# A change to a kernel

A Trainium2 kernel in Tile. Each change is traced through the code before it is run; then its result is given, and at the end why.

## The inputs

From the reference program:

~~~python
D_MODEL = 1024
BATCH = 1
SEQ = 2048
DEPTH = 1
DEC_BATCH = 1
DEC_SEQ = 64
PAST_LEN = 512
CHUNK = 64
D_PLE = 256
D_A = 1024
CONV_W = 3
H_B = 8
K_B = 128
V_B = 128
D_B = H_B * V_B
SPLIT_SIZES = (D_A, D_A, D_A, D_A, H_B * K_B, H_B * K_B, D_B, D_B, D_MODEL, D_MODEL)
N_IN = 4 * D_A + 2 * H_B * K_B + 2 * D_B + 2 * D_MODEL
EPS = 1e-6
QK_SCALE = K_B ** -0.5
kernel_name = 'hybrid_shortconv_hgrn2_stream_step'
_drawn_inputs = setup_inputs
def setup_inputs(seed: int = 0) -> dict:
    key = jax.random.key(seed)
    ks = jax.random.split(key, 20)
    nrm = jax.random.normal
    f32 = jnp.float32
    return {
        'x_prompt': nrm(ks[0], (BATCH, SEQ, D_MODEL), f32),
        'x_sample': nrm(ks[1], (DEC_BATCH, DEC_SEQ, D_MODEL), f32),
        'state_conv': nrm(ks[2], (DEPTH, DEC_BATCH, CONV_W - 1, D_A), f32),
        'state_hgrn': 0.5 * nrm(ks[3], (DEPTH, DEC_BATCH, H_B, K_B, V_B), f32),
        'p_prompt': nrm(ks[4], (DEPTH, BATCH, SEQ, D_PLE), f32),
        'p_sample': nrm(ks[5], (DEPTH, DEC_BATCH, DEC_SEQ, D_PLE), f32),
        'w_in': nrm(ks[6], (DEPTH, D_MODEL, N_IN), f32) * D_MODEL ** -0.5,
        'conv_w': nrm(ks[7], (DEPTH, CONV_W, D_A), f32) * CONV_W ** -0.5,
        'lb_raw': 0.1 * nrm(ks[8], (DEPTH + 1, H_B * K_B), f32),
        'g_pre': 1.0 + 0.05 * nrm(ks[9], (DEPTH, D_MODEL), f32),
        'g_onorm': 1.0 + 0.05 * nrm(ks[10], (DEPTH, D_B), f32),
        'w_a_out': nrm(ks[11], (DEPTH, D_A, D_MODEL), f32) * D_A ** -0.5,
        'w_b_out': nrm(ks[12], (DEPTH, D_B, D_MODEL), f32) * D_B ** -0.5,
        'w_o': nrm(ks[13], (DEPTH, D_MODEL, D_MODEL), f32) * D_MODEL ** -0.5,
        'g_post': 1.0 + 0.05 * nrm(ks[14], (DEPTH, D_MODEL), f32),
        'g_ple': 1.0 + 0.05 * nrm(ks[15], (DEPTH, D_MODEL), f32),
        'w_ple_gate': nrm(ks[16], (DEPTH, D_MODEL, D_MODEL), f32) * D_MODEL ** -0.5,
        'w_ple_proj': nrm(ks[17], (DEPTH, D_PLE, D_MODEL), f32) * D_PLE ** -0.5,
    }
def setup_inputs(seed=0):
    import zlib
    import numpy as np
    out = dict(_drawn_inputs(seed))
    spreads = {}
    factors = {'g_ple': 8.0}
    for name, (base, spread) in spreads.items():
        noise = np.random.default_rng([zlib.crc32(name.encode()), seed]).standard_normal(out[name].shape)
        drawn = base * np.exp(spread * noise) if base else spread * noise
        out[name] = __import__('jax').numpy.asarray(drawn.astype(out[name].dtype))
    for name, factor in factors.items():
        out[name] = (out[name] * factor).astype(out[name].dtype)
    return out
~~~

## The kernel

This version passes the check below. Parts that the changes do not touch are left out, as marked.

~~~python
from contextlib import ExitStack, nullcontext
from functools import partial
from itertools import zip_longest
import concourse.bass as bass
import concourse.tile as tile
from concourse import mybir
from concourse.masks import make_identity
from concourse._compat import with_exitstack
F32 = mybir.dt.float32
F32R = mybir.dt.float32r
I32 = mybir.dt.int32
AF = mybir.ActivationFunctionType
ALU = mybir.AluOpType
PSUM = bass.MemoryType.PSUM
DRAM = bass.MemoryType.DRAM
P = 128
D = 1024
KB = D // P
KH = KB // 2
NH = 8
CH = 64
SEQ = 2048
DEC = 64
TOK = SEQ + DEC
PLE = 256
EPS = 1e-6
# ... lines 27 to 37 stand in the diff
STEPS_AT += (36, 37, 40, 41, 42, 43, 49, 53)
STEPS_AT += (57, 58, 65, 67, 68, 69, 70, 76)
# ... lines 40 to 49 stand in the diff
                    groups.append(dict(off=o, len=min(2 * CH, b - o), sample=sample, first=t0 + o == 0, end=o + 2 * CH >= b))
# ... lines 51 to 58 stand in the diff
    ("c", "S3", "T3", True, False),
    ("d", "S1", "T1", True, False),
# ... lines 61 to 83 left out
):
    nc = tc.nc
    V, A, G, T, SP = nc.vector, nc.scalar, nc.gpsimd, nc.tensor, nc.sync
    blocks = plan()
    NPART = max(len(b["parts"]) for b in blocks)
    const = ctx.enter_context(tc.tile_pool(name="const", bufs=1))
    wp = ctx.enter_context(tc.tile_pool(name="wp", bufs=4))
    ring = ctx.enter_context(tc.tile_pool(name="ring", bufs=RING))
    small = ctx.enter_context(tc.tile_pool(name="small", bufs=4))
    dram = ctx.enter_context(tc.tile_pool(name="dram", bufs=1, space=DRAM))
    psg = ctx.enter_context(tc.tile_pool(name="psg", bufs=5, space=PSUM))
    psa = ctx.enter_context(tc.tile_pool(name="psa", bufs=3, space=PSUM))
    uid = [0]
# ... lines 97 to 113 stand in the diff
    V.memset(ones, 1.0)
    mhalf = const.tile([P, 1], F32, tag="mhalf", name="mhalf")
    V.memset(mhalf, -0.5)
    vec = const.tile([P, 9, KB], F32, tag="vec", name="vec")
# ... lines 118 to 126 stand in the diff
    lb0, lb1 = vec[:, 7, :], vec[:, 8, :]
    hist_p = const.tile([P, KB, 2], F32, tag="histp", name="hist_p")
# ... lines 129 to 132 left out
    def constants():
# ... lines 134 to 154 left out
        V.tensor_tensor(lb, lb, tmp, ALU.mult)
        V.tensor_scalar(omlb, lb, -1.0, 1.0, ALU.mult, ALU.add)
        V.tensor_scalar(nomlb, lb, 1.0, -1.0, ALU.mult, ALU.add)
# ... lines 158 to 164 stand in the diff
        raw = wp.tile([P, 4, P], F32, tag="raw", name=nm("raw"), bufs=5)
        SP.dma_start(raw, src)
        return raw
# ... lines 168 to 172 left out
        return wp.tile([P, 4, P], F32R, tag="lo", name=nm("lo"))
    def sum_tile(dt=F32):
        return wp.tile([P, 4, P], dt, tag="s", name=nm("s"), bufs=3)
    def split_w(raw, key=None, queue=SP):
        hi = wp.tile([P, 4, P], F32R, tag="hi", name=nm("hi"), bufs=5)
# ... lines 178 to 182 left out
        lo = wp.tile([P, 4, P], F32R, tag="lo", name=nm("lo"))
# ... lines 184 to 189 left out
        parts = []
# ... lines 191 to 196 left out
    last, hooks, copies, adds = [None], [], [None], [None]
# ... lines 198 to 219 left out
        for i, _ in enumerate(gen):
# ... lines 221 to 233 left out
        queue = SP if first else G
# ... lines 235 to 270 left out
        nxt = load(*groups[0])
# ... lines 272 to 291 left out
                yield
# ... lines 293 to 302 stand in the diff
                add = partial(T.matmul, ps[bank], skip_group_check=not start)
                add(hi[:, k, :], xhi, start=start and k == 0, stop=False)
                add(hi[:, k, :], xlo, start=False, stop=False)
# ... lines 306 to 310 left out
        for n, (bank, _, _, _, stop) in enumerate(PRODUCTS):
# ... lines 312 to 318 stand in the diff
                if n == 2 and mid is not None:
                    mid(copied.ins)
# ... lines 321 to 325 left out
            elif n == 5:
                sink(1, 0, u2, ps["c"])
                adds[0] = V.tensor_tensor(got[1], got[1], got[2], ALU.add).ins
                sink(1, 1, u2, got[1])
            elif n == 6:
# ... lines 331 to 341 stand in the diff
        if y is None:
            A.copy(dst, x)
        else:
            V.tensor_tensor(dst, x, y, ALU.add)
    def plain_group(i1, i2, hs, sink, raws=None, between=None):
        w, ps = {}, {}
        def split_of(c, h):
            key = ((i1, i2)[c], h)
            raw = raws[c, h] if raws else load_raw(w_blk[key])
# ... lines 351 to 355 left out
        def add(c, ks):
# ... lines 357 to 365 stand in the diff
        if between:
# ... lines 367 to 373 left out
        for c in range(2):
            if not between:
                with placed():
                    add(c, range(KB))
# ... lines 378 to 391 stand in the diff
            return narrow(t)
        return narrow(dict(B11=b11, B21=b21, T3=b12, T4=b21, T1=b11, B22=b22)[name])
    def in_turn(stages, operand):
        todo = [(st, n) for st in stages for n in range(7)]
# ... lines 396 to 400 left out
        for i, (st, n) in enumerate(todo):
            if n == 0:
                st["mid"], st["bank"] = [], {}
            xs = made.pop(i)
            for g in range(KH):
                i1, i2 = st["idx"] + g, st["idx"] + KH + g
                with tc.high_priority():
# ... lines 408 to 414 stand in the diff
                    xhi, xlo = xs[k]
                    add(hi[:, k, :], xhi, start=start and k == 0, stop=False)
                    add(hi[:, k, :], xlo, start=False, stop=False)
                    last[0] = add(lo[:, k, :], xhi, start=False, stop=k == KH - 1).ins
# ... lines 419 to 425 stand in the diff
                if n == 1:
                    st["sink"](g, 0, 0, ps, None)
                elif n == 2:
                    adds[0] = V.tensor_tensor(u2, u2, ps, ALU.add).ins
                elif n == 3:
                    with tc.high_priority():
                        copies[0] = A.copy(p7, ps).ins
# ... lines 433 to 439 stand in the diff
                    st["sink"](g, 1, 1, u2, p7)
                elif n == 6:
                    st["sink"](g, 0, 1, u2, ps)
# ... lines 443 to 446 left out
    def mm3(ps, w, act, k, c, ks=range(KB)):
        hi, lo = w[k // 4]
        xhi, xlo = act[k]
        T.matmul(ps, hi[:, k % 4, :], xhi[:, c], start=k == ks[0], stop=False)
        T.matmul(ps, hi[:, k % 4, :], xlo[:, c], start=False, stop=False)
        last[0] = T.matmul(ps, lo[:, k % 4, :], xhi[:, c], start=False, stop=k == ks[-1]).ins
    def cols_of(s):
        return slice(s["off"], s["off"] + s["n"])
    def gemm(idx, act, segs, anew=False):
# ... lines 456 to 462 stand in the diff
            hook()
# ... lines 464 to 470 stand in the diff
                for row, w in zip(pss, ws):
                    for ps, s in zip(row, segs):
# ... lines 473 to 479 left out
    def tiles_of(n):
        return [(i, min(i * P, n - P)) for i in range((n + P - 1) // P)]
    def rstd_of(ms_ap, out_ap, scale, start=0):
        scaled = V.tensor_scalar(out_ap, ms_ap, scale, EPS, ALU.mult, ALU.add).ins
        shape = [out_ap.shape[0], out_ap.shape[1]]
        G.tensor_tensor(out_ap, out_ap, mhalf[start : start + shape[0], :].to_broadcast(shape), ALU.pow)
        return scaled
    def cols_tile(n):
        return small.tile([P, (n + P - 1) // P], F32, tag=f"cols{n}", name=nm("cols"))
    def spread(cols, n):
        pb = ps_attn()
        with placed():
# ... lines 492 to 501 stand in the diff
        cols = cols_tile(n)
        with placed():
            for i, o in tiles_of(n):
                T.matmul(pc[:, i : i + 1], acc[:, o : o + P], ones, start=True, stop=True)
        rstd_of(pc[:, : cols.shape[1]], cols, 1.0 / D)
        return cols
    def col_rstds(accs, n):
        nt = len(tiles_of(n))
        cols = small.tile([P, nt * len(accs)], F32, tag=f"colsum{len(accs)}", name=nm("colsum"))
        parts = [cols[:, i * nt : (i + 1) * nt] for i in range(len(accs))]
        for acc, part in zip(accs, parts):
# ... lines 513 to 519 left out
    def rms(acc, out, segs, copy=A.copy):
        cols = col_rstds([acc[:, cols_of(sg)] for sg in segs], segs[0]["n"])
        yield
        for sg, col in zip(segs, cols):
            copy(out[:, cols_of(sg)], spread(col, sg["n"]))
        yield
    def sum_squares(j, src, acc, n):
# ... lines 527 to 542 stand in the diff
            for cols, o, i in todo[n : n + 2]:
                xts = [rt(512), rt(512)]
                for q, xt in enumerate(xts):
                    G.dma_start(xt, x_tok[o : o + P, q * 512 : q * 512 + 512])
                nxt.append((cols, i, xts))
            for cols, i, xts in now:
# ... lines 549 to 553 left out
                rstd_of(sc[:, 0:1], cols[:, i : i + 1], 1.0 / D)
            yield
    def sums_of(hc, pair):
# ... lines 557 to 563 stand in the diff
        V.tensor_tensor(half(t, 1), b21, half(t, 0), ALU.subtract)
        return s, t
    def split_sums(hc, s, t):
# ... lines 567 to 581 stand in the diff
            pair = asked
            for x, k in zip(pair, (i, i + KH)):
# ... lines 584 to 590 stand in the diff
            yield
            V.tensor_tensor(half(t, 0), b22, half(s, 0), ALU.subtract)
            V.tensor_tensor(half(t, 1), b21, half(t, 0), ALU.subtract)
            yield
            for sums_, lower, upper in ((s, "T1", "T3"), (t, "T2", "T4")):
                hi, lo = split_rt(sums_)
                hc[lower].append((half(hi, 0), half(lo, 0)))
                hc[upper].append((half(hi, 1), half(lo, 1)))
                yield
            hi, lo = split_rt(pair[1])
            hc["B21"].append((half(hi, 0), half(lo, 0)))
            hc["B22"].append((half(hi, 1), half(lo, 1)))
            yield
            if i + 1 < KH:
                asked = [load(i + 1), load(i + 1 + KH)]
            yield
    summed = []
    def first_operands(hc, rs, xs, hs):
        ends, added = [], []
        for k in range(KB):
# ... lines 611 to 621 stand in the diff
                hc["B21"].append(hs[k][0])
                hc["B22"].append(hs[k][1])
# ... lines 624 to 632 left out
    def gate_sink(outs):
        def sink(c, h, x, y):
# ... lines 635 to 638 left out
            else:
                into(half(outs[1], h), x, y)
                if h == 1:
                    A.activation(outs[1], outs[1], AF.Sigmoid)
# ... lines 643 to 654 stand in the diff
    def path_a(bl, hc, a, first, extra, ready=None):
        for j in range(KB):
            next(extra, None)
# ... lines 658 to 673 stand in the diff
                    into(half(ct, h), x, y)
# ... lines 675 to 681 left out
            for (o, ln, _), q, hist in zip(bl["runs"], pos, hists):
                d = conv[:, o : o + ln]
                A.mul(d, u[:, q : q + ln], cw[0][:, j : j + 1])
# ... lines 685 to 691 stand in the diff
                else:
                    A.activation(half(z, h), whole(x, y), AF.Silu)
            if j == KB - 1 and ready is not None:
# ... lines 695 to 698 left out
            a.append(split_rt(conv) if first else conv)
    def chunks(t):
        return t.rearrange("p (c t) -> p c t", t=CH)
# ... lines 702 to 708 stand in the diff
            else:
                into(half(qe, h), x, y)
        if hs and hd == 0:
# ... lines 712 to 726 stand in the diff
                A.activation(eq, lg, AF.Exp)
                exps = A.activation(lg, lg, AF.Exp, scale=-1.0).ins
# ... lines 729 to 732 left out
            for g in bl["groups"]:
                if g["sample"]:
# ... lines 735 to 751 stand in the diff
            V.scalar_tensor_tensor(qe, qe, QK_SCALE, eq, ALU.mult, ALU.mult)
            V.tensor_tensor(chunks(qx), chunks(qe), f.unsqueeze(2).to_broadcast([P, nch, CH]), ALU.mult)
# ... lines 754 to 761 left out
        return dict(eq=eq, f=f, ka=ka, kb=kb, qe=qe, qx=qx, vt=vt, z=z, last=bl["last"], carry=None)
    def cols3(t, nt):
        return t[:, : nt * P].rearrange("p (g c) -> p g c", c=P)
    def head_attn(ip, gs, d, hd):
        nt, ln = len(gs), gs[0]["len"]
        o0, n = gs[0]["off"], nt * ln
        qe, z, att = d["qe"], d["z"], atts[ip]
# ... lines 769 to 775 left out
                return small.tile([P, 1, P], F32, tag="one", name=nm("one"), bufs=5)
# ... lines 777 to 783 left out
        with placed():
            for i, g in enumerate(gs):
                T.transpose(p_k[:, i * P : i * P + P], cols(d["kb"], g), ident)
            for i, g in enumerate(gs):
                T.transpose(p_v[:, i * P : i * P + P], cols(d["vt"], g), ident)
# ... lines 789 to 798 stand in the diff
        with placed():
            for i, g in enumerate(gs):
                o = g["off"]
                if not single and i % 2 == 0:
                    m = min(2, nt - i)
                    T.matmul(firsts(p_a, i * P, m), d["ka"][:, o // 2 : o // 2 + P], firsts(qe, o, m), start=True, stop=True)
                T.matmul(p_a[:, i * P + CH : i * P + P], cols(d["kb"], g), qe[:, o + ln - CH : o + ln], start=True, stop=True)
        pa3 = cols3(p_a, nt)
# ... lines 807 to 813 stand in the diff
        yield
        p_u = ps_attn()
# ... lines 816 to 870 left out
    def path_b(bl, hc, first, kept, fills, hs, extra):
        def step_of(gen, extra):
            next(gen)
# ... lines 874 to 880 stand in the diff
        for hd in range(NH):
            d = head_prep(bl, hc, hd, first, hs)
# ... lines 883 to 886 left out
            wait = 3 if first and hd == 0 else 0
            for i, before in enumerate((wait, 0, wait, 1)):
                hooks.extend([None] * before)
# ... lines 890 to 898 stand in the diff
            if held is not None:
                hi, lo = held[j]
            else:
                raw = wp.tile([P, 4, P], F32, tag="raw", name=nm("raw"), bufs=5)[:, :2, :]
                SP.dma_start(raw, w_ple[j])
                with tc.high_priority():
                    hi = wp.tile([P, 4, P], F32R, tag="hi", name=nm("hi"), bufs=5)[:, :2, :]
# ... lines 906 to 914 stand in the diff
                    last[0] = T.matmul(pp, lo[:, k, :], xhi[:, c], start=False, stop=k == 1).ins
                with tc.high_priority():
                    if shared and j < 4 and s is bl["segs"][1]:
                        V.tensor_copy(t[:, c], pp)
                    else:
                        copied = copies[0] = A.copy(t[:, c], pp).ins
# ... lines 921 to 927 stand in the diff
                    SP.dma_start(lows["p", j], lo.bitcast(F32))
            with behind_all((copied,) if hooks else ()):
# ... lines 930 to 936 stand in the diff
        return t
    def merge(bl, a, kept, extra, ops, ready):
        segs = bl["segs"]
        ob, m, mg, loaded = [], [], [], {}
# ... lines 941 to 945 left out
        for j, pss in enumerate(gemms(W_A, a, segs)):
# ... lines 947 to 959 left out
        for j, pss in enumerate(gemms(W_B, ob, segs)):
# ... lines 961 to 996 left out
    def out_in_turn(mg, xo, acc):
        xo.extend([None] * KB)
        begun = set()
# ... lines 1000 to 1022 stand in the diff
        copy = V.tensor_copy if bl["last"] else A.copy
        yield from rms(acc, rs, segs, copy)
# ... lines 1025 to 1031 left out
            yield
        yield from rms(acc2, rs2, segs, copy)
# ... lines 1034 to 1049 stand in the diff
    def final_gate(bl, segs, h2, kept, queue=G):
        def fetch(j):
            return [reload(kept[kind, j]) for kind in "xp"] if j < KB else None
        nxt = fetch(0)
# ... lines 1054 to 1070 stand in the diff
            for hi, lo in h2[-KH:]:
                split(lo.bitcast(F32), hi, lo)
            yield
    def gate_in_turn(bl, h2, xo, kept):
# ... lines 1075 to 1086 stand in the diff
            with behind_all(m for m in copies + adds if m is not None):
                for gen, n in todo:
                    run(gen, n)
# ... lines 1090 to 1095 stand in the diff
    with tc.high_priority():
        ph0 = load_p(blocks[0], SP)
        raws = [rt(4 * P).rearrange("p (j k c) -> p j k c", j=2, c=P) for _ in range(KH)]
        raws = [raw[:, j] for raw in raws for j in range(2)]
        xs, w1 = [], {}
        def ask_ple(*js):
            for j in js:
# ... lines 1103 to 1110 stand in the diff
        ask_ple(0, 1)
        ask_x(2)
# ... lines 1113 to 1122 left out
        def held_split(j):
            both = rt(4 * P, F32R).rearrange("p (h k c) -> p h k c", h=2, c=P)
# ... lines 1125 to 1139 stand in the diff
        return ends
    for n, ks in enumerate(((0,), (1, 2), (3, 4), (5,), (6,), (7,))):
# ... lines 1142 to 1144 left out
        with placed():
            run(first_ple, 1)
# ... lines 1147 to 1158 stand in the diff
    ops = first_operands(hc, rs, xs, hs)
    second_ple = ple(blocks[1], ph, kepts[1], held)
    with behind_all(done):
        run(ops, 2)
    def next_k():
# ... lines 1164 to 1170 stand in the diff
    run(second_ple)
    run(ops)
    constants()
    fills = gates(blocks[0], hc, kepts[0], True)
    for bi, bl in enumerate(blocks):
        first, kept = bi == 0, kepts[bi]
        segs = bl["segs"]
# ... lines 1178 to 1182 left out
        nxt = None if bl["last"] else blocks[bi + 1]
        cols, a_first = [], []
# ... lines 1185 to 1200 left out
        if first:
            next(sums_ahead)
# ... lines 1203 to 1209 stand in the diff
                counts[at] += 1
            spread_out((ops, counts))
        if first:
            rows1 = []
            mg = merge(bl, a, kept, sums_ahead, ops, lambda ts: rows1.extend(narrow(half(t, 0)) for t in ts))
# ... lines 1215 to 1240 left out
        if nxt:
# ... lines 1242 to 1246 left out
            if first:
                run(final_gate(bl, segs, h2, kept))
        else:
            plans = (0, 2, 1, 1, 0, 1, 2, 2, 2, 2), (1, 0, 1, 1, 2, 1, 2, 2, 1, 0, 1, 2, 2, 2, 2)
            spread_out((norms[1], plans[1]), (norms[0], plans[0]))
            raws = load_p(bl, G)
            for j, _ in enumerate(final_gate(blocks[bi - 1], segs, rows2, kepts[bi - 1], SP)):
                if j == 3:
                    ph = [split_rt(raw) for raw in raws]
            run(ple(bl, ph, kept))
            assert not hooks
            first_rows = [narrow(half(t, 0)) for t in h2[:KH]]
# ... lines 1259 to 1261 left out
def kernel(**inputs):
# ... lines 1263 to 1277 left out
    arrays = dict(
        x_tok=x,
        x_fm=x.T,
        p_fm=p.T,
# ... lines 1282 to 1284 left out
        hist0=i["state_conv"][0, 0].reshape(2, KB, P).transpose(2, 1, 0),
        s0=i["state_hgrn"][0, 0],
# ... lines 1287 to 1293 stand in the diff
        hybrid_step(tc, **args)
    r = run_bass_kernel_spmd(nc, [arrays], core_ids=[0]).results[0]
    y = np.ascontiguousarray(r["y_fm"].T)
    conv = [np.ascontiguousarray(r[k].transpose(2, 1, 0)).reshape(1, 1, 2, D) for k in ("conv_p", "conv_s")]
    st = [r[k].reshape(1, 1, NH, P, P) for k in ("hgrn_p", "hgrn_s")]
    xp = np.concatenate([y[:CUT], y[CUT + DEC :]], 0).reshape(1, SEQ, D)
    return xp, y[CUT : CUT + DEC].reshape(1, DEC, D), conv[0], st[0], conv[1], st[1]
~~~

## The check

Each version is built for the chip and then run in the instruction-level simulator with its race detector on. The run must end, and the outputs must be finite and agree with the reference within bounds. A version can fail by a data race, a semaphore race, a deadlock, NaN or inf, wrong values, a read of memory that it has not written, or a refusal by the build. The simulator fills memory that was never written with NaN and refuses most reads of bytes that still belong to an earlier tile. Tile gives a tile its slot at its first write; tiles of one tag take their slots in the order in which the code first writes them, while other ready work may be reordered; a deadlock over slots is found when the kernel is built. The race detector takes semaphore waits and drains, with what follows from them, as order. Queue order serves between TensorE's matmuls and transposes, except in the row-tile case below; on another engine it does not order a compute instruction's write after an earlier compute instruction's read, whatever the distance. It also counts as data races, when nothing orders them, two engines on one PSUM bank and 32-partition quadrant, reads included; two matmuls from different row tiles of one tiling mode into one bank and quadrant; and two Pool instructions in which different Q7 cores both read or both write the same 16 partitions, the cores being counted from each operand's start partition. A wait on an engine's compute instruction covers its earlier compute instructions. Most reads of SBUF or PSUM bytes last written under another tensor's name are refused, padding included.

## Change 1, to the kernel above

~~~diff
--- before.py
+++ after.py
@@ -27,11 +27,10 @@
 QK_SCALE = 128 ** -0.5
 VA, BA, CA, ZA, QQ, FF, IV, ZB, GA, GB = range(10)
 W_A, W_B, W_O, W_G = 80, 88, 96, 104
-CUT = 1344
-BN = 704
-HN = BN // 2
-NB = TOK // BN
-RING = 51
+SIZES = (768, 704, 640)
+CUT = 1408
+MAXN = max(SIZES)
+RING = 50
 HALVES = 9
 LEAD = 7
 STEPS_AT = (0, 8, 9, 10, 12, 13, 14, 15, 20)
@@ -40,10 +39,11 @@
 STEPS_AT += (80, 81, 82, 83)
 def plan():
     out = []
-    for t0 in range(0, TOK, BN):
+    for i, n in enumerate(SIZES):
+        t0 = sum(SIZES[:i])
         runs, groups = [], []
         for lo, hi, sample in ((0, CUT, False), (CUT, CUT + DEC, True), (CUT + DEC, TOK, False)):
-            a, b = max(lo, t0) - t0, min(hi, t0 + BN) - t0
+            a, b = max(lo, t0) - t0, min(hi, t0 + n) - t0
             if a < b:
                 runs.append((a, b - a, sample))
                 for o in range(a, b, 2 * CH):
@@ -51,8 +51,8 @@
         npair = sum(g["len"] == 2 * CH for g in groups)
         assert all(g["len"] == 2 * CH for g in groups[:npair])
         parts = [groups[i : min(i + 4, npair)] for i in range(0, npair, 4)] + [[g] for g in groups[npair:]]
-        halves = [dict(t0=t0 + o, off=o, n=HN) for o in (0, HN)]
-        out.append(dict(t0=t0, n=BN, runs=runs, npair=npair, parts=parts, groups=groups, segs=halves, last=t0 + BN == TOK))
+        halves = [dict(t0=t0 + o, off=o, n=n // 2) for o in (0, n // 2)]
+        out.append(dict(t0=t0, n=n, runs=runs, npair=npair, parts=parts, groups=groups, segs=halves, last=t0 + n == TOK))
     return out
 PRODUCTS = (
     ("a", "A11", "B11", True, False),
@@ -97,17 +97,18 @@
     def nm(s):
         uid[0] += 1
         return f"{s}_{uid[0]}"
-    def rt(n=BN, dt=F32):
-        t = ring.tile([P, BN + 4], dt, tag="r", name=nm("r"))
-        return t if n is None else t[:, :n]
-    def hf(n=HN):
-        return ring.tile([P, HN + 32], F32, tag="hf", name=nm("hf"), bufs=HALVES)[:, :n]
+    def rt(n=MAXN + 2, dt=F32):
+        return ring.tile([P, MAXN + 2], dt, tag="r", name=nm("r"))[:, :n]
+    def hf(n):
+        return ring.tile([P, MAXN // 2], F32, tag="hf", name=nm("hf"), bufs=HALVES)[:, :n]
+    def wide(x):
+        return x.shape[1]
     def ps_attn():
         return psa.tile([P, 512], F32, tag="pa", name=nm("pa"))
-    def ps_gemm():
-        return psg.tile([P, 512], F32, tag="pg", name=nm("pg"))[:, :HN]
-    def spill(kind, j):
-        return dram.tile([P, BN], F32, tag=f"{kind}{j}", name=nm(kind), bufs=2)
+    def ps_gemm(n):
+        return psg.tile([P, 512], F32, tag="pg", name=nm("pg"))[:, :n]
+    def spill(kind, j, n):
+        return dram.tile([P, MAXN], F32, tag=f"{kind}{j}", name=nm(kind), bufs=2)[:, :n]
     ident = const.tile([P, P], F32, tag="ident", name="ident")
     make_identity(nc, ident)
     ones = const.tile([P, 1], F32, tag="ones", name="ones")
@@ -118,9 +119,9 @@
     g_pre, g_on, g_post, g_ple = (vec[:, i, :] for i in range(4))
     cw = [vec[:, 4 + i, :] for i in range(3)]
     caus = const.tile([P, 2, P], I32, tag="caus", name="caus")
-    keep = const.tile([P, BN], F32, tag="keep", name="keep")
+    keep = const.tile([P, MAXN], F32, tag="keep", name="keep")
     atts = [
-        const.tile([P, max(len(b["parts"][i]) for b in blocks), P], F32, tag=f"att{i}", name=f"att{i}") for i in range(NPART)
+        const.tile([P, max(len(b["parts"][i]) for b in blocks if i < len(b["parts"])), P], F32, tag=f"att{i}", name=f"att{i}") for i in range(NPART)
     ]
     lbt = const.tile([P, 4, KB], F32, tag="lbt", name="lbt")
     lb, omlb, nomlb, tmp = (lbt[:, i, :] for i in range(4))
@@ -158,7 +159,7 @@
     def split(src, hi, lo):
         return A.copy(hi, src).ins, V.tensor_tensor(lo, src, hi.bitcast(F32), ALU.subtract).ins
     def split_rt(src):
-        hi, lo = rt(dt=F32R), rt(dt=F32R)
+        hi, lo = rt(wide(src), F32R), rt(wide(src), F32R)
         split(src, hi, lo)
         return hi, lo
     def load_raw(src):
@@ -293,10 +294,11 @@
     def sgroup(i1, i2, hc, sink, first, mid=None, by_k=False):
         w = combined(i1, i2, first)
         ps, got = {}, {}
+        hn = wide(hc["B11"][0][0])
         def product(n, ks):
             bank, block, operand, start, _ = PRODUCTS[n]
             if bank not in ps:
-                ps[bank] = ps_gemm()
+                ps[bank] = ps_gemm(hn)
             hi, lo = w[block]
             for k in ks:
                 xhi, xlo = hc[operand][k]
@@ -312,7 +314,7 @@
             if n >= 4 or not by_k:
                 product(n, range(KH))
             if not stop:
-                got[n] = hf()
+                got[n] = hf(hn)
                 with tc.high_priority():
                     copied = A.copy(got[n], ps[bank])
                 copies[0] = copied.ins
@@ -331,11 +333,12 @@
                 sink(0, 1, u2, ps["d"])
             hook()
     def half(t, h):
-        return t[:, h * HN : (h + 1) * HN]
+        n = wide(t) // 2
+        return t[:, h * n : (h + 1) * n]
     def whole(x, y):
         if y is None:
             return x
-        t = hf()
+        t = hf(wide(x))
         V.tensor_tensor(t, x, y, ALU.add)
         return t
     def into(dst, x, y):
@@ -357,9 +360,9 @@
             for k in ks:
                 hi, lo = w[c, k // KH]
                 for h in range(2):
+                    xhi, xlo = hs[k][h]
                     if (c, h) not in ps:
-                        ps[c, h] = ps_gemm()
-                    xhi, xlo = hs[k][h]
+                        ps[c, h] = ps_gemm(wide(xhi))
                     T.matmul(ps[c, h], hi[:, k % KH, :], xhi, start=k == 0, stop=False)
                     T.matmul(ps[c, h], hi[:, k % KH, :], xlo, start=False, stop=False)
                     last[0] = T.matmul(ps[c, h], lo[:, k % KH, :], xhi, start=False, stop=k == KB - 1).ins
@@ -378,14 +381,14 @@
             for h in range(2):
                 sink(c, h, ps[c, h], None)
     def narrow(src):
-        one = rt(dt=F32R)
+        one = rt(2 * wide(src), F32R)
         split(src, half(one, 0), half(one, 1))
         return half(one, 0), half(one, 1)
     def operand_of(raw, name, k):
         (b11, b12), (b21, b22) = ([half(raw[i], h) for h in range(2)] for i in (k, k + KH))
         if name == "T2":
             V.tensor_tensor(b11, b12, b11, ALU.subtract)
-            t = hf()
+            t = hf(wide(b11))
             V.tensor_tensor(t, b22, b11, ALU.subtract)
             V.tensor_tensor(b12, b22, b12, ALU.subtract)
             V.tensor_tensor(b21, b21, t, ALU.subtract)
@@ -408,7 +411,7 @@
                     hi, lo = kept_w(i1, i2, IN_TURN[n][0], IN_TURN[n][0] in st["anew"])
                 start = n in (0, 2, 3, 5)
                 if start:
-                    st["bank"][g] = ps_gemm()
+                    st["bank"][g] = ps_gemm(wide(xs[0][0]))
                 ps = st["bank"][g]
                 add = partial(T.matmul, ps, skip_group_check=not start)
                 for k in range(KH):
@@ -419,7 +422,7 @@
                 if n == 6:
                     prepare(i + 1, g)
                 if n == 0:
-                    st["mid"].append(rt())
+                    st["mid"].append(rt(2 * wide(ps)))
                     with tc.high_priority():
                         copies[0] = A.copy(half(st["mid"][g], 0), ps).ins
                 u2, p7 = half(st["mid"][g], 0), half(st["mid"][g], 1)
@@ -433,7 +436,7 @@
                 elif n == 4:
                     st["sink"](g, 1, 0, u2, ps)
                 elif n == 5:
-                    p5 = hf()
+                    p5 = hf(wide(ps))
                     with tc.high_priority():
                         copies[0] = A.copy(p5, ps).ins
                     adds[0] = V.tensor_tensor(p7, p7, p5, ALU.add).ins
@@ -456,7 +459,7 @@
         w = load_w(idx, anew)
         outs = []
         for s in segs:
-            ps = ps_gemm()
+            ps = ps_gemm(s["n"])
             for k in range(KB):
                 mm3(ps, w, act, k, cols_of(s))
             outs.append(ps)
@@ -464,7 +467,7 @@
         return outs
     def gemm_late(idxs, act, segs, late):
         ws = [load_w(i) for i in idxs]
-        pss = [[ps_gemm() for _ in segs] for _ in idxs]
+        pss = [[ps_gemm(s["n"]) for s in segs] for _ in idxs]
         ks = [k for k in range(KB) if k != late] + [late]
         for part in (ks[:-1], ks[-1:]):
             with placed() if len(part) == 1 else nullcontext():
@@ -492,10 +495,10 @@
             for i, o in tiles_of(n):
                 T.transpose(pb[:, o : o + P], cols[:, i : i + 1].to_broadcast([P, P]), ident)
         return pb[:, :n]
-    def spread_all(cols):
-        rs = rt()
+    def spread_all(cols, n):
+        rs = rt(n)
         for h in range(2):
-            A.copy(half(rs, h), spread(cols[h], HN))
+            A.copy(half(rs, h), spread(cols[h], n // 2))
         return rs
     def col_rstd(acc, n):
         pc = ps_attn()
@@ -527,16 +530,16 @@
         if j == 0:
             A.activation(acc, src, AF.Square)
         else:
-            sq = hf() if n == HN else rt(n)
+            sq = hf(n) if n <= MAXN // 2 else rt(n)
             A.activation(sq, src, AF.Square)
             V.tensor_tensor(acc, acc, sq, ALU.add)
     def load_x(bl, k):
-        t = rt()
-        G.dma_start(t, x_fm[k * P : (k + 1) * P, bl["t0"] : bl["t0"] + BN])
+        t = rt(bl["n"])
+        G.dma_start(t, x_fm[k * P : (k + 1) * P, bl["t0"] : bl["t0"] + bl["n"]])
         return t
     def row_rstd(bl, out):
-        out.extend(cols_tile(HN) for _ in bl["segs"])
-        todo = [(cols, s["t0"] + o, i) for cols, s in zip(out, bl["segs"]) for i, o in tiles_of(HN)]
+        out.extend(cols_tile(s["n"]) for s in bl["segs"])
+        todo = [(cols, s["t0"] + o, i) for cols, s in zip(out, bl["segs"]) for i, o in tiles_of(s["n"])]
         nxt = []
         for n in range(0, len(todo) + 2, 2):
             now, nxt = nxt, []
@@ -557,7 +560,7 @@
         return split_sums(hc, *add_sums(pair))
     def add_sums(pair):
         (b11, b12), (b21, b22) = ([half(x, h) for h in range(2)] for x in pair)
-        s, t = rt(), rt()
+        s, t = rt(wide(pair[0])), rt(wide(pair[0]))
         V.tensor_tensor(half(s, 0), b12, b11, ALU.subtract)
         V.tensor_tensor(half(s, 1), b22, b12, ALU.subtract)
         V.tensor_tensor(half(t, 0), b22, half(s, 0), ALU.subtract)
@@ -567,15 +570,15 @@
         hi, lo = split_rt(s)
         hc["T3"].append((half(hi, 1), half(lo, 1)))
         hc["T1"].append((half(hi, 0), half(lo, 0)))
-        hi, lo = rt(dt=F32R), rt(dt=F32R)
+        hi, lo = rt(wide(t), F32R), rt(wide(t), F32R)
         done = split(t, hi, lo)
         hc["T2"].append((half(hi, 0), half(lo, 0)))
         hc["T4"].append((half(hi, 1), half(lo, 1)))
         return done
     def scaled_x(xk, k, rs):
         return V.scalar_tensor_tensor(xk, xk, g_pre[:, k : k + 1], rs, ALU.mult, ALU.mult)
-    def operands_in_steps(hc, cols, load):
-        rs = spread_all(cols)
+    def operands_in_steps(hc, cols, load, n):
+        rs = spread_all(cols, n)
         asked = [load(0), load(KH)]
         yield
         for i in range(KH):
@@ -584,7 +587,7 @@
                 scaled_x(x, k, rs)
                 yield
             (b11, b12), (b21, b22) = ([half(x, h) for h in range(2)] for x in pair)
-            s, t = rt(), rt()
+            s, t = rt(n), rt(n)
             hc["B11"].append(narrow(b11))
             V.tensor_tensor(half(s, 0), b12, b11, ALU.subtract)
             V.tensor_tensor(half(s, 1), b22, b12, ALU.subtract)
@@ -611,11 +614,11 @@
             with behind_all(ends[k - 2][1:] if k >= 2 else ()):
                 scaled_x(xs[k], k, rs)
             if k < KH:
-                tiles = [rt(dt=F32R) for _ in range(2)]
+                tiles = [rt(wide(xs[k]), F32R) for _ in range(2)]
                 ends.append([split(half(xs[k], h), half(tiles[h], 0), half(tiles[h], 1)) for h in range(2)][-1])
                 hs.append([(half(one, 0), half(one, 1)) for one in tiles])
             else:
-                hi, lo = rt(dt=F32R), rt(dt=F32R)
+                hi, lo = rt(wide(xs[k]), F32R), rt(wide(xs[k]), F32R)
                 ends.append(split(xs[k], hi, lo))
                 hs.append([(half(hi, h), half(lo, h)) for h in range(2)])
                 hc["B11"].append(hs[k - KH][0])
@@ -643,12 +646,12 @@
         return sink
     def keep_gates(kept, kind, j, outs):
         for q, t in enumerate(outs):
-            kept[kind, j + q] = spill(f"g{kind}_", j + q)
+            kept[kind, j + q] = spill(f"g{kind}_", j + q, wide(t))
             G.dma_start(kept[kind, j + q], t)
     def gates(bl, hc, kept, first):
         groups = [(kind, j) for kind in (GA, GB) for j in range(0, KB, 2)]
         for kind, j in groups[: -1 if first else None]:
-            outs = [rt(), rt()]
+            outs = [rt(bl["n"]), rt(bl["n"])]
             sgroup(kind * 8 + j, kind * 8 + j + 1, hc, gate_sink(outs), first, by_k=(kind, j) == groups[0] and not first)
             keep_gates(kept, kind, j, outs)
             yield
@@ -658,16 +661,17 @@
             n = bl["n"]
             pos = [r[0] + 2 * i for i, r in enumerate(bl["runs"])]
             hists = [hist_s if r[2] else hist_p for r in bl["runs"]]
-            ct, u, conv = rt(), rt(None), rt()
+            ct, u, conv = rt(n), rt(), rt(n)
+            hn = n // 2
             for q, hist in zip(pos, hists):
                 G.tensor_copy(u[:, q : q + 2], hist[:, j, :])
             left = {}
             def times_u(h, v):
                 for (o, ln, _), q in zip(bl["runs"], pos):
-                    lo, hi = max(o, h * HN), min(o + ln, (h + 1) * HN)
+                    lo, hi = max(o, h * hn), min(o + ln, (h + 1) * hn)
                     if lo < hi:
                         V.tensor_tensor(
-                            u[:, q + 2 + lo - o : q + 2 + hi - o], v[:, lo - h * HN : hi - h * HN], ct[:, lo:hi], ALU.mult
+                            u[:, q + 2 + lo - o : q + 2 + hi - o], v[:, lo - h * hn : hi - h * hn], ct[:, lo:hi], ALU.mult
                         )
             def sink_u(c, h, x, y):
                 if c == 1:
@@ -685,7 +689,7 @@
                 for w in (1, 2):
                     V.scalar_tensor_tensor(d, u[:, q + w : q + w + ln], cw[w][:, j : j + 1], d, ALU.mult, ALU.add)
                 G.tensor_copy(hist[:, j, :], u[:, q + ln : q + ln + 2])
-            z, b = rt(), rt()
+            z, b = rt(n), rt(n)
             def sink_z(c, h, x, y):
                 if c == 1:
                     into(half(b, h), x, y)
@@ -702,7 +706,9 @@
     def head_prep(bl, hc, hd, first, hs):
         n, npair = bl["n"], bl["npair"]
         nch, np1 = n // CH, npair * P
-        sf, qe = rt(), rt()
+        two_n = npair // 2
+        np2 = two_n * 2 * P
+        sf, qe = rt(n), rt(n)
         def sink_f(c, h, x, y):
             if c == 0:
                 A.activation(half(sf, h), whole(x, y), AF.Sigmoid)
@@ -712,15 +718,18 @@
             plain_group(FF * 8, QQ * 8, hs, sink_f)
         else:
             sgroup(FF * 8 + hd, QQ * 8 + hd, hc, sink_f, first)
-        lg, b, eq = rt(), rt(), rt()
+        lg, b, eq = rt(n), rt(n), rt(n)
         A.activation(lg, sf, AF.Ln, bias=lb[:, hd : hd + 1], scale=omlb[:, hd : hd + 1])
         A.activation(sf, sf, AF.Identity, bias=omlb[:, hd : hd + 1], scale=nomlb[:, hd : hd + 1])
         V.tensor_tensor_scan(b, keep[:, :n], lg, 0.0, ALU.mult, ALU.add)
         ref = chunks(b)[:, :, CH // 2 - 1 : CH // 2]
         V.tensor_tensor(chunks(lg), chunks(b), ref.to_broadcast([P, nch, CH]), ALU.subtract)
-        qc = small.tile([P, 2, BN // CH], F32, tag="qc", name=nm("qc"))
+        qc = small.tile([P, 2, MAXN // CH], F32, tag="qc", name=nm("qc"))
         f, r = qc[:, 0, :nch], qc[:, 1, :nch]
-        ka, kb, qx, vt, z = hf(HN + 32), rt(), rt(), rt(), rt()
+        ka, kb, qx, vt, z = hf(MAXN // 2), rt(n), rt(n), rt(n), rt(n)
+        na = (nch + 1) // 2 * CH
+        if npair % 2 and na < np1 // 2 + CH:
+            G.memset(ka[:, na : np1 // 2 + CH], 0.0)
         def scaled(after):
             with tc.issue_after(after):
                 A.activation(r, ref.rearrange("p c o -> p (c o)"), AF.Exp)
@@ -735,17 +744,20 @@
                     c = g["off"] // CH
                     V.tensor_copy(f[:, c : c + 1], r[:, c : c + 1])
             f2 = f[:, 1 : 2 * npair : 2]
-            ka3 = ka[:, : (nch + 1) // 2 * CH].rearrange("p (g t) -> p g t", t=CH)
-            two = kb[:, : 4 * P].rearrange("p (c q t) -> p c q t", q=4, t=CH)
-            rest = kb[:, 4 * P : np1].rearrange("p (g c t) -> p g c t", c=2, t=CH)[:, :, 0, :]
+            ka3 = ka[:, :na].rearrange("p (g t) -> p g t", t=CH)
+            two = kb[:, :np2].rearrange("p (c q t) -> p c q t", q=4, t=CH)
             def pairs(x, at):
-                return x[:, : 4 * P].rearrange("p (c e h t) -> p c e h t", e=2, h=2, t=CH)[:, :, :, at, :]
+                return x[:, :np2].rearrange("p (c e h t) -> p c e h t", e=2, h=2, t=CH)[:, :, :, at, :]
             V.tensor_tensor(ka3, chunks(sf)[:, 0:nch:2, :], chunks(lg)[:, 0:nch:2, :], ALU.mult)
             V.tensor_tensor(two[:, :, 1:3, :], pairs(sf, 1), pairs(lg, 1), ALU.mult)
-            V.tensor_tensor(kb[:, 4 * P :], sf[:, 4 * P :], lg[:, 4 * P :], ALU.mult)
-            by = f2[:, :4].rearrange("p (c e) -> p c e", e=2).unsqueeze(3).to_broadcast([P, 2, 2, CH])
-            V.tensor_tensor(two[:, :, 0:4:3, :], ka3[:, :4, :].rearrange("p (c e) t -> p c e t", e=2), by, ALU.mult)
-            V.tensor_tensor(rest, ka3[:, 4:npair, :], f2[:, 4:npair].unsqueeze(2).to_broadcast([P, npair - 4, CH]), ALU.mult)
+            if np2 < n:
+                V.tensor_tensor(kb[:, np2:], sf[:, np2:], lg[:, np2:], ALU.mult)
+            by = f2[:, : 2 * two_n].rearrange("p (c e) -> p c e", e=2).unsqueeze(3).to_broadcast([P, two_n, 2, CH])
+            V.tensor_tensor(two[:, :, 0:4:3, :], ka3[:, : 2 * two_n, :].rearrange("p (c e) t -> p c e t", e=2), by, ALU.mult)
+            if npair % 2:
+                V.tensor_tensor(
+                    kb[:, np2 : np2 + CH], ka3[:, npair - 1, :], f2[:, npair - 1 : npair].to_broadcast([P, CH]), ALU.mult
+                )
         def queries():
             f1, f2 = f[:, 0 : 2 * npair : 2], f[:, 1 : 2 * npair : 2]
             V.tensor_tensor(f2, f2, f1, ALU.mult)
@@ -789,10 +801,10 @@
         kt, v = tile3(0), tile3(1)
         A.copy(kt[rows], cols3(p_k, nt)[rows])
         pv3 = cols3(p_v, nt)
-        if nt == 4:
-            A.copy(v[:, 0:4:2, :], pv3[:, 0:4:2, :])
-            A.copy(v[:CH, 1:4:2, :], pv3[CH:, 1:4:2, :])
-            A.copy(v[CH:, 1:4:2, :], pv3[:CH, 1:4:2, :])
+        if nt % 2 == 0:
+            A.copy(v[:, 0:nt:2, :], pv3[:, 0:nt:2, :])
+            A.copy(v[:CH, 1:nt:2, :], pv3[CH:, 1:nt:2, :])
+            A.copy(v[CH:, 1:nt:2, :], pv3[:CH, 1:nt:2, :])
         else:
             A.copy(v[rows], pv3[rows])
         p_a = ps_attn()
@@ -807,7 +819,7 @@
         if single:
             V.copy_predicated(att[CH:, :1, CH:], caus[CH:, :1, CH:], pa3[CH:, :, CH:])
         elif nt == 1:
-            V.copy_predicated(att, caus[:, :1], pa3)
+            V.copy_predicated(att[:, :1], caus[:, :1], pa3)
         else:
             att4, pa4 = (x.rearrange("p (c e) t -> p c e t", e=2) for x in (att[:, :nt], pa3))
             V.copy_predicated(att4, caus.unsqueeze(1).to_broadcast([P, nt // 2, 2, P]), pa4)
@@ -874,7 +886,7 @@
             if extra is not None:
                 piece(extra)
         def keep_z(hd, z):
-            kept["o", hd] = spill("o", hd)
+            kept["o", hd] = spill("o", hd, wide(z))
             G.dma_start(kept["o", hd], z)
         if extra is not None:
             next(extra)
@@ -890,9 +902,10 @@
                 hooks.extend(partial(step_of, g, extra if i == 0 else None) for g in attn)
             hooks.append(partial(keep_z, hd, d["z"]))
     def load_p(bl, queue):
-        raws = [rt(), rt()]
+        n = bl["n"]
+        raws = [rt(n), rt(n)]
         for k, raw in enumerate(raws):
-            queue.dma_start(raw, p_fm[k * P : (k + 1) * P, bl["t0"] : bl["t0"] + BN])
+            queue.dma_start(raw, p_fm[k * P : (k + 1) * P, bl["t0"] : bl["t0"] + n])
         return raws
     def ple(bl, ph, kept, held=None, shared=False):
         for j in range(KB):
@@ -906,9 +919,9 @@
                     lo = low_tile()[:, :2, :]
                     A.copy(hi, raw)
                     SP.dma_start(lo.bitcast(F32), lows["p", j])
-            t = rt()
+            t = rt(bl["n"])
             for s in bl["segs"]:
-                pp, c = ps_attn()[:, :HN], cols_of(s)
+                pp, c = ps_attn()[:, : s["n"]], cols_of(s)
                 for k, (xhi, xlo) in enumerate(ph):
                     T.matmul(pp, hi[:, k, :], xhi[:, c], start=k == 0, stop=False)
                     T.matmul(pp, hi[:, k, :], xlo[:, c], start=False, stop=False)
@@ -921,7 +934,7 @@
             if bl["last"]:
                 kept["p", j] = t
             else:
-                kept["p", j] = spill("p", j)
+                kept["p", j] = spill("p", j, wide(t))
                 G.dma_start(kept["p", j], t)
                 if not shared:
                     lows["p", j] = dram.tile([P, 2, P], F32, tag=f"lop{j}", name=nm("low"), bufs=1)
@@ -930,7 +943,7 @@
                 hook()
             yield
     def reload(d, pace=False):
-        t = rt()
+        t = rt(wide(d))
         dma = G.dma_start(t, d)
         if pace:
             paced(dma)
@@ -1000,23 +1013,23 @@
         def sink(g, c, h, x, y):
             j = g + c * KH
             if not acc:
-                acc.append(rt())
+                acc.append(rt(wide(mg[0])))
             if xo[j] is None:
-                xo[j] = rt()
+                xo[j] = rt(wide(mg[0]))
             v = half(xo[j], h)
             into(v, x, y)
-            sum_squares(int(h in begun), v, half(acc[0], h), HN)
+            sum_squares(int(h in begun), v, half(acc[0], h), wide(v))
             begun.add(h)
         return dict(idx=W_O, raw=mg, sink=sink, anew=())
     def final_norm(bl, segs, xo, acc, h2, kept, raw=False):
-        c = slice(segs[0]["off"], segs[-1]["off"] + HN)
-        n = len(segs) * HN
-        acc2, rs, rs2 = rt(), rt(), rt()
+        c = slice(segs[0]["off"], segs[-1]["off"] + segs[-1]["n"])
+        n = sum(sg["n"] for sg in segs)
+        acc2, rs, rs2 = rt(bl["n"]), rt(bl["n"]), rt(bl["n"])
         xks = []
         def fetch():
             j = len(xks)
             if j < KB:
-                xks.append(rt())
+                xks.append(rt(bl["n"]))
                 G.dma_start(xks[j][:, c], x_fm[j * P : (j + 1) * P, segs[0]["t0"] : segs[0]["t0"] + n])
         for _ in range(3 if bl["last"] else 4):
             fetch()
@@ -1034,16 +1047,16 @@
         for j in range(KB):
             xj = xo[j][:, c]
             if kept is not None:
-                kept["x", j] = spill("x", j)
+                kept["x", j] = spill("x", j, bl["n"])
                 G.dma_start(kept["x", j], xo[j])
             if len(h2) <= j:
-                h2.append(rt() if raw else (rt(dt=F32R), rt(dt=F32R)))
-            t = h2[j] if raw else rt()
+                h2.append(rt(bl["n"]) if raw else (rt(bl["n"], F32R), rt(bl["n"], F32R)))
+            t = h2[j] if raw else rt(bl["n"])
             V.scalar_tensor_tensor(t[:, c], xj, g_ple[:, j : j + 1], rs2[:, c], ALU.mult, ALU.mult)
             if not raw:
                 split(t[:, c], h2[j][0][:, c], h2[j][1][:, c])
             elif kept is not None:
-                kept["h2", j] = spill("h2", j)
+                kept["h2", j] = spill("h2", j, bl["n"])
                 G.dma_start(kept["h2", j], t)
                 h2[j] = None
             yield
@@ -1054,17 +1067,17 @@
         for j in range(KB):
             pss = gemm(W_G + j, h2, segs)
             (xj, pj), nxt = nxt, fetch(j + 1)
-            t = rt()
+            t = rt(bl["n"])
             for s, ps in zip(segs, pss):
                 A.activation(t[:, cols_of(s)], ps, AF.Sigmoid)
             V.tensor_tensor(t, pj, t, ALU.mult)
             V.tensor_tensor(t, t, xj, ALU.add)
-            queue.dma_start(y_fm[j * P : (j + 1) * P, bl["t0"] : bl["t0"] + BN], t)
+            queue.dma_start(y_fm[j * P : (j + 1) * P, bl["t0"] : bl["t0"] + bl["n"]], t)
             yield
     def rows_again(kept, h2):
         for _ in range(2):
             for j in range(len(h2), len(h2) + KH):
-                hi, lo = rt(dt=F32R), rt(dt=F32R)
+                hi, lo = (rt(wide(kept["h2", j]), F32R) for _ in range(2))
                 paced(G.dma_start(lo.bitcast(F32), kept["h2", j]))
                 h2.append((hi, lo))
             yield
@@ -1075,12 +1088,12 @@
         def sink(g, c, h, x, y):
             j = g + c * KH
             v = whole(x, y)
-            gate = hf() if y is None else v
+            gate = hf(wide(v)) if y is None else v
             A.activation(gate, v, AF.Sigmoid)
             V.tensor_tensor(gate, gate, half(kept["p", j], h), ALU.mult)
             V.tensor_tensor(gate, gate, half(xo[j], h), ALU.add)
-            o = bl["t0"] + h * HN
-            (SP if (c, h) == (0, 1) else G).dma_start(y_fm[j * P : (j + 1) * P, o : o + HN], gate)
+            o = bl["t0"] + h * wide(v)
+            (SP if (c, h) == (0, 1) else G).dma_start(y_fm[j * P : (j + 1) * P, o : o + wide(v)], gate)
         return dict(idx=W_G, raw=h2, sink=sink, anew=())
     def spread_out(*plans):
         def steps(todo):
@@ -1090,6 +1103,7 @@
         for counts in zip_longest(*(plan for _, plan in plans), fillvalue=0):
             todo = [(gen, n) for (gen, _), n in zip(plans, counts) if n]
             hooks.append(partial(steps, todo) if todo else None)
+    n0 = blocks[0]["n"]
     kepts = [{} for _ in blocks]
     A.dma_start(vec, vecs)
     A.dma_start(hist_s, hist0)
@@ -1103,8 +1117,8 @@
                 SP.dma_start(raws[j], w_ple[j])
         def ask_x(n):
             for k in range(len(xs), len(xs) + n):
-                xs.append(rt())
-                SP.dma_start(xs[k], x_fm[k * P : (k + 1) * P, :BN])
+                xs.append(rt(n0))
+                SP.dma_start(xs[k], x_fm[k * P : (k + 1) * P, :n0])
         def ask_w(h):
             for c in range(2):
                 w1[c, h] = load_raw(w_blk[GB * 8 + KB - 2 + c, h])
@@ -1125,15 +1139,15 @@
             held.append((both[:, 0], both[:, 1]))
             return split(raws[j], *held[j])
         def split_p(raws):
-            out = [(rt(dt=F32R), rt(dt=F32R)) for _ in raws]
+            out = [(rt(wide(raw), F32R), rt(wide(raw), F32R)) for raw in raws]
             return out, [split(raw, *hl) for raw, hl in zip(raws, out)][-1]
         ph, done = split_p(ph0)
         with behind_all(done):
             done = [held_split(j) for j in range(2)][-1]
     first_ple = ple(blocks[0], ph, kepts[0], held, True)
-    acc, rs = rt(), rt()
+    acc, rs = rt(n0), rt(n0)
     def add_square(k):
-        sq = rt() if k else acc
+        sq = rt(n0) if k else acc
         ends = [A.activation(sq, xs[k], AF.Square).ins]
         if k:
             ends.append(V.tensor_tensor(acc, acc, sq, ALU.add).ins)
@@ -1147,12 +1161,12 @@
         with behind_all(done):
             done = held_split(n + 2)
     with behind_all((*done, *copies)):
-        cols = [col_rstd(half(acc, h), HN) for h in range(2)]
+        cols = [col_rstd(half(acc, h), n0 // 2) for h in range(2)]
         ph, done = split_p(ph1)
     with placed():
         run(first_ple, 1)
     with behind_all(done):
-        cols = [spread(col, HN) for col in cols]
+        cols = [spread(col, n0 // 2) for col in cols]
         done = A.copy(half(rs, 0), cols[0]).ins, V.tensor_copy(half(rs, 1), cols[1]).ins
     run(first_ple)
     hc, hs = new_operands(), []
@@ -1164,7 +1178,7 @@
         with placed():
             run(second_ple, 1)
         run(ops, 1)
-    outs = [rt(), rt()]
+    outs = [rt(n0), rt(n0)]
     with behind_all(done):
         plain_group(GB * 8 + KB - 2, GB * 8 + KB - 1, hs, gate_sink(outs), w1, next_k)
     keep_gates(kepts[0], GB, KB - 2, outs)
@@ -1203,7 +1217,7 @@
         mg, xo, h2, acc = [], [], [], []
         if nxt:
             hc = new_operands()
-            ops = operands_in_steps(hc, cols, partial(load_x, nxt))
+            ops = operands_in_steps(hc, cols, partial(load_x, nxt), nxt["n"])
         def steps_at(places, n):
             counts = [0] * n
             for at in places:
@@ -1287,7 +1301,7 @@
     )
     arrays = {k: np.ascontiguousarray(v) for k, v in arrays.items()}
     outs = dict(y_fm=(D, TOK), conv_p=(P, KB, 2), conv_s=(P, KB, 2), hgrn_p=(NH, P, P), hgrn_s=(NH, P, P))
-    nc = bacc.Bacc("TRN2", target_bir_lowering=False, num_devices=1)
+    nc = bacc.Bacc("TRN2", target_bir_lowering=False, num_devices=1, dynamic_dma_scratch_size=4096)
     args = {k: nc.dram_tensor(k, a.shape, mybir.dt.from_np(a.dtype), kind="ExternalInput").ap() for k, a in arrays.items()}
     args |= {k: nc.dram_tensor(k, s, F32, kind="ExternalOutput").ap() for k, s in outs.items()}
     with tile.TileContext(nc) as tc:
~~~

### Trace

1. The hunks, in the diff's order.
   - Constants: `SIZES = (768, 704, 640)`, `CUT` 1408, `MAXN` 768, `RING` 50.
   - `plan`: a start, length, groups and half segments per block.
   - Helpers: `rt`, `hf`, `ps_gemm`, `spill` (tags `r`, `hf`, `pg`, DRAM kinds) take widths, and `wide` is new.
   - `keep`, `atts`: wider, and guarded against missing parts.
   - `split_rt`, `sgroup`, `half`, `whole`, `plain_group`, `narrow`, `operand_of`, `in_turn`: widths from operands; `gemm`, `gemm_late`: widths from the segments.
   - `spread_all`, `sum_squares`, `load_x`, `row_rstd`, the operand builders, `gates`, `path_a`: widths.
   - `head_prep`: general pair packing and a `G.memset` on `ka`. `head_attn`: even `nt`, and `att[:, :1]`.
   - `load_p`, `ple`, `reload`, `out_in_turn`, `final_norm`, `final_gate`, `rows_again`, `gate_in_turn`: widths.
   - Opening: `n0`. `operands_in_steps` gets `nxt["n"]`. DMA scratch becomes 4096.

2. The plan by hand.
   - Block 0: `t0` 0, n 768, six pairs, parts of 4 and 2, halves at 0 and 384.
   - Block 1: `t0` 768, n 704, prompt 0..640, sample 640..704, parts 4, 1, single, halves of 352.
   - Block 2: `t0` 1472, n 640, five pairs, parts 4 and 1, halves of 320, and 1472 + 640 = 2112 = `TOK`.
   - `NPART` is 3. The guard `if i < len(b["parts"])` stops an index error for part 2, and att1 gets two slots. The indices close.

3. Does SBUF still fit?
   - A ring tile was 708 * 4 = 2832 B, padded to 2848, and 51 of them take 145248 B.
   - It is now 770 * 4 = 3080 B, padded to 3104, and 50 take 155200 B, so growth is 9952 B.
   - `hf` stays at 384 * 4 = 1536 B. `keep` adds 256 B and att1 adds 512 B. `qc` is 96 B padded both times. Two more `cols{n}` tags with 4 bufs of 32 B add 256 B.
   - The sum is 10976 B. The Trainium skill's SBUF page counts 16 KiB per partition as DMA-descriptor scratch, and the argument 4096 gives back 12288 B. That leaves 1312 B over the old layout.
   - PSUM tiles stay [P, 512], and 384 columns are within one bank.
   - A Pool-queue load here is 128 contiguous rows, about 9 descriptors per engine and side, so the smaller scratch shows no overflow in the printed lines.

4. Does `u` hold its history columns? `rt()` gives 770 columns. Block 0 has one run and needs 768 + 2 = 770. Block 1 has runs at 0 and 642 and needs 708. Block 2 needs 642. All fit, the first exactly.

5. `head_prep` with six pairs.
   - nch 12, np2 768, na 384. `two[:, :, 1:3, :]` and `two[:, :, 0:4:3, :]` cover all 768 columns of `kb`, and the guard `np2 < n` skips the empty tail.
   - The matmul weights `ka[:, o // 2 : o // 2 + P]` for o = 512 are 256..384, which is the end of `ka`.
   - Groups 4 and 5 are packed with the odd one swapped. `if nt % 2 == 0` swaps `v` to match, and the `att4` branch uses both halves of `caus`. Both agree.

6. `head_prep` with five pairs.
   - Block 1: nch 11, np2 512, na 384, so `na < np1 // 2 + CH` is 384 < 384, false. The sixth `ka` chunk comes from chunk 10.
   - Block 2: nch 10, na 320, so the memset covers 320..384, which the m = 1 matmul reads at 256..384. The bytes are written under `ka`'s own name before that read.
   - `kb[:, 512:]` is written, then 512..576 is replaced with `ka3[:, 4, :]` times f2[4]. Pool writing SBUF is legal and the ranges are disjoint. This closes.

7. Norm columns. `tiles_of(384)` starts at 0, 128, 256; 352 at 0, 128, 224; 320 at 0, 128, 192. Each covers its width in three columns, and `spread` fills pb[:, :n] fully. `sum_squares` uses `hf` up to 384 and `rt` above. Closed.

8. Slots. The ring loses one tile. Block 0's operands hold about 28 of them, and `path_a` adds 16 for `a` by j = 7 plus a few temporaries. The lines that decide the peak (hook order, `tile3`, the loop body) are left out, so a slot deadlock cannot be shown or excluded.

9. Reloads. `spill` slices to n, `reload` and `rows_again` take `wide` of that slice, and the DRAM writes cover the same n. For block 1 this gives `xj`, `pj` and the `h2` rows 704 columns each.

10. Which segments meet which block? The loop sets `segs = bl["segs"]`. In block 0, `final_gate(bl, segs, h2, kept)` pairs block 0 with its own halves. In the last trip, bi = 2, the call is `final_gate(blocks[bi - 1], segs, rows2, kepts[bi - 1], SP)`. Its block is 1 with n = 704, while `segs` belongs to block 2: off 0 and 320, n 320 each. Before the change every block had halves at 0 and 352, so the mix was harmless. Is it still?

11. Inside that call, j = 0.
    - `pss = gemm(W_G + j, h2, segs)` fills two [P, 320] banks from columns 0..320 and 320..640.
    - `t = rt(bl["n"])` is a 704-wide view with no prior write.
    - `A.activation(t[:, cols_of(s)], ps, AF.Sigmoid)` writes 0..320, then 320..640.
    - `V.tensor_tensor(t, pj, t, ALU.mult)` reads t[:, 0:704]. Columns 640..704, 64 fp32 or 256 bytes per partition, have no writer under this name.
    - The slot was recycled many times, so those bytes still belong to an earlier ring tile. The same happens for j = 1..7.
    - The shapes of the two operands match at 704, so the build sees nothing illegal. Waits do not supply the missing write.

12. Could a left-out line rebind `segs`? The printed assignment is the only one shown in the loop and the call is an unchanged line of the kernel. No printed line undoes it.

13. Weighing. The pair packing, the `ka` tail, `u`'s width and the space total all close. The ring count stays open as a possible build deadlock. The read in `final_gate` for block 1 is certain on every schedule, and it comes before any comparison of values, where the 64 sample columns would also be wrong. The forecast is that the simulator refuses the read of t's last 64 columns.

Verdict before the run: it reads memory that it has not written, or goes out of bounds (chance of passing: 6 in 100).

### Result

The version read memory that it had not written, or went out of bounds.

~~~text
RuntimeError: Attempt to read data for sbuf tensor r_7271_30984 (id: 5530) accessed memory that's potentially conflicting with
  - r_5273_22176 (line 101, id: 3892)
  - r_6296_26695 (line 101, id: 4684)
~~~

## Trying a fix

Steps 10 and 11 found it: r_7271_30984 fits `t` in `final_gate` for block 1, and r_5273_22176 and r_6296_26695 (line 101, `rt`) are earlier ring tiles under its unwritten columns 640..704. The call must pass block 1's own halves; no other printed call mixes blocks.

~~~diff
--- before.py
+++ after.py
@@ -1265,5 +1265,5 @@
             spread_out((norms[1], plans[1]), (norms[0], plans[0]))
             raws = load_p(bl, G)
-            for j, _ in enumerate(final_gate(blocks[bi - 1], segs, rows2, kepts[bi - 1], SP)):
+            for j, _ in enumerate(final_gate(blocks[bi - 1], blocks[bi - 1]["segs"], rows2, kepts[bi - 1], SP)):
                 if j == 3:
                     ph = [split_rt(raw) for raw in raws]
~~~

With halves at 0 and 352, the two Sigmoid writes cover all 704 columns of `t`, and `rows2` is 704 wide, so both matmul groups read written bytes and one bank still holds 352 columns. No tile or byte is added. The build already passed its slot check, which leaves the later part of block 2 and left-out lines as the risk; a pass is likely. Chance of passing: 85 in 100.

The patched version passed the check.

The patched version passed, which confirms the choice of segments; it was not run on a chip. It cures the fault: block 1's halves of 352 fill `t`, and `gemm` computes the columns that were missing. No overlap and no part of the change is given up. The selection could also be made inside `final_gate` from `bl["segs"]`. The change's other hunks were not tested alone.

## Why change 1 failed

The deciding rule, that most reads of bytes belonging to an earlier tile are refused, comes from the stated check. Before the change every block had halves of `HN` = 352, so another block's `segs` gave the same columns; unequal `SIZES` removed that. On a chip, by the code, stale bytes would be multiplied by `pj` and sent to `y_fm` for tokens 1408..1472, the sample rows. That was not run.

The trace in hindsight. The forecast was right. Steps 10 and 11 decided it, by comparing the block passed with the block that `segs` came from, then counting 640 written columns against 704 read.

The "about 28" of step 8 is the count for `hc` (4 + 8 + 16). Until head 0's `plain_group`, `hs` keeps four second-half tiles besides, which makes 32 up to there.

Steps 8 and 12 were left open by left-out lines. The failing run already reached the simulator, so the build had found no slot deadlock with `RING` 50 (step 8) and the space fits (step 3). Step 12 is borne out, since the patched version changes only that argument. Whether the scratch of 4096 suffices on a chip was not run.

To carry over. When equal block sizes become unequal, check each call that handles another block's data for arguments still taken from the current block, and compare the columns written through its segments with the full-width reads of the same tile.
